# A change to a kernel

A Trainium2 kernel in raw Bass. Each change is traced through the code before it is run; then its result is given, and at the end why.

## The inputs

From the reference program:

~~~python
D_MODEL = 2048
BATCH = 1
SEQ = 512
DEPTH = 1
DEC_BATCH = 8
DEC_SEQ = 1
PAST_LEN = 2048
PAGE_SIZE = 128
WINDOWS = (128, 512, 2048)
DILATIONS = (1, 4, 16)
N_GROUPS = 3
A_HEADS = 8
A_HEAD_DIM = 128
A_QKV = N_GROUPS * A_HEADS * A_HEAD_DIM
A_WIDTH = A_HEADS * A_HEAD_DIM
R_HEADS = 8
R_KEY_DIM = 256
R_VAL_DIM = 256
R_QK = R_HEADS * R_KEY_DIM
R_WIDTH = R_HEADS * R_VAL_DIM
R_CHUNK = 128
PLE_DIM = 256
EPS = 1e-6
SPLITS = (A_QKV, A_QKV, A_QKV, A_WIDTH, R_QK, R_QK, R_WIDTH, R_WIDTH, D_MODEL, D_MODEL)
N_IN = 3 * A_QKV + A_WIDTH + 2 * R_QK + 2 * R_WIDTH + 2 * D_MODEL
kernel_name = 'hybrid_dilated_attn_retention_step'
_drawn_inputs = setup_inputs
def setup_inputs(seed: int = 0) -> dict:
    key = jax.random.key(seed)
    ks = jax.random.split(key, 20)
    f32 = jnp.float32
    def nrm(k, shape, scale):
        return scale * jax.random.normal(k, shape, f32)
    def win_shape(w):
        return (DEPTH, DEC_BATCH, min(w, PAST_LEN), 2, A_HEADS, A_HEAD_DIM)
    return {
        'x_prompt': nrm(ks[0], (BATCH, SEQ, D_MODEL), 1.0),
        'x_sample': nrm(ks[1], (DEC_BATCH, DEC_SEQ, D_MODEL), 1.0),
        'cache_win0': nrm(ks[2], win_shape(WINDOWS[0]), 1.0),
        'cache_win1': nrm(ks[3], win_shape(WINDOWS[1]), 1.0),
        'cache_win2': nrm(ks[4], win_shape(WINDOWS[2]), 1.0),
        'state_ret': nrm(ks[5], (DEPTH, DEC_BATCH, R_HEADS, R_KEY_DIM, R_VAL_DIM), 0.25),
        'p_prompt': nrm(ks[6], (DEPTH, BATCH, SEQ, PLE_DIM), 1.0),
        'p_sample': nrm(ks[7], (DEPTH, DEC_BATCH, DEC_SEQ, PLE_DIM), 1.0),
        'g_pre': 1.0 + nrm(ks[8], (DEPTH, D_MODEL), 0.02),
        'w_in': nrm(ks[9], (DEPTH, D_MODEL, N_IN), D_MODEL ** -0.5),
        'g_ret': 1.0 + nrm(ks[10], (DEPTH, R_WIDTH), 0.02),
        'w_a_out': nrm(ks[11], (DEPTH, A_WIDTH, D_MODEL), A_WIDTH ** -0.5),
        'w_r_out': nrm(ks[12], (DEPTH, R_WIDTH, D_MODEL), R_WIDTH ** -0.5),
        'w_o': nrm(ks[13], (DEPTH, D_MODEL, D_MODEL), D_MODEL ** -0.5),
        'g_post': 1.0 + nrm(ks[14], (DEPTH, D_MODEL), 0.02),
        'w_ple_gate': nrm(ks[15], (DEPTH, D_MODEL, D_MODEL), D_MODEL ** -0.5),
        'w_ple_proj': nrm(ks[16], (DEPTH, PLE_DIM, D_MODEL), PLE_DIM ** -0.5),
    }
def setup_inputs(seed=0):
    import zlib
    import numpy as np
    out = dict(_drawn_inputs(seed))
    spreads = {}
    factors = {}
    for name, (base, spread) in spreads.items():
        noise = np.random.default_rng([zlib.crc32(name.encode()), seed]).standard_normal(out[name].shape)
        drawn = base * np.exp(spread * noise) if base else spread * noise
        out[name] = __import__('jax').numpy.asarray(drawn.astype(out[name].dtype))
    for name, factor in factors.items():
        out[name] = (out[name] * factor).astype(out[name].dtype)
    return out
~~~

## The kernel

This version passes the check below. Parts that the changes do not touch are left out, as marked.

~~~python
from contextlib import ExitStack
import numpy as np
import concourse.bass as bass
from concourse import mybir
from concourse.alu_op_type import AluOpType as ALU
F32 = mybir.dt.float32
F32R = mybir.dt.float32r
ACT = mybir.ActivationFunctionType
AX = mybir.AxisListType
P = 128
D = 2048
KD = D // P
T = 512
TB = T // P
NS = 8
TC = T + NS
HC = TC // 2
H = 8
G = 3
# ... lines 20 to 23 left out
NK = 128
RK = 256
PLE = 256
EPS = 1e-6
# ... lines 28 to 40 left out
class Count:
    def __init__(self, units, starts=None):
        self.units, self.n = units, dict(starts or {})
    def due(self, s, skip=0):
        self.n[id(s)] = self.n.get(id(s), 0) + 1 + skip
        return self.units.get(id(s), 1) * self.n[id(s)]
    def skip(self, s, n=1):
# ... lines 48 to 51 left out
    def add(self, name, bank):
        self.per_bank[bank] += 1
        self.of.setdefault(name, []).append(self.per_bank[bank])
class FillsRead:
    def __init__(self, fills):
        self.fills, self.n = fills, {}
    def due(self, name):
        self.n[name] = self.n.get(name, -1) + 1
        return self.fills.of[name][self.n[name]]
EIGHT = 8
# ... lines 62 to 68 left out
AHEAD = 3
class Pair:
    def __init__(self, mode, w, cols, first, nth):
        self.mode, self.w, self.cols, self.first, self.nth = mode, w, cols, first, nth
        self.n = len(OPS[mode])
        self.sums = 0
def build(nc, x_prompt, x_sample, cache0, cache1, cache2, state, p_prompt, p_sample, g_pre, w_in, g_ret,
# ... lines 76 to 87 left out
    def sem(name):
        return stack.enter_context(nc.semaphore(name))
# ... lines 90 to 93 left out
    def add_pair(mode, w, cols):
        first = pairs[-1].first + pairs[-1].n if pairs else 0
# ... lines 96 to 121 left out
    U = stack.enter_context(nc.sbuf_tensor("moving", [P, 2, KD, TC], F32R))
    W = stack.enter_context(nc.sbuf_tensor("weights", [P, AHEAD, 2, EIGHT, P], F32R))
    raw = stack.enter_context(nc.sbuf_tensor("raw_weights", [P, 2, 8, 2, P], F32))
    ident = stack.enter_context(nc.sbuf_tensor("ident", [P, P], F32))
    one = stack.enter_context(nc.sbuf_tensor("one", [P, P], F32))
    mean_rk = stack.enter_context(nc.sbuf_tensor("mean_rk", [P, P], F32))
    mean_d = stack.enter_context(nc.sbuf_tensor("mean_d", [P, P], F32))
    small = stack.enter_context(nc.sbuf_tensor("small", [P, 256], F32))
# ... lines 130 to 132 left out
    zs = stack.enter_context(nc.sbuf_tensor("sampled", [P, ZT * NS], F32))
# ... lines 134 to 144 left out
    acc = stack.enter_context(nc.psum_tensor("acc", [P, 2, 2, 512], F32))
    aux = stack.enter_context(nc.psum_tensor("aux", [P, 4, 512], F32))
# ... lines 147 to 149 left out
    eps = small[:, 120:121]
# ... lines 151 to 155 left out
    rdiag = zs[:, 0:(TB + 1) * P].rearrange("p (t c) -> p t c", t=TB + 1)
# ... lines 157 to 170 left out
    xT = t(KD, TC)
    rstd, utmp = t(TC), t(4, TC)
    x_nat, xs_nat = [x_rows[:, n, :] for n in range(TB)], x_rows[:, TB, :]
# ... lines 174 to 203 left out
    NR = H * NS
# ... lines 205 to 212 left out
    t = carve(2 * 2 * TC)
    X = t(8, TC)
    sg_in, tmp = t(2, TC), t(TC)
    p_rows = t(2 * TC)
    projected_6 = t(6, TC)
    p_nat, ps_nat = p_rows[:, 0:TB * PLE].rearrange("p (t c) -> p t c", t=TB), t(PLE)
    pT = [turned[:, n] for n in range(2)]
    projected = [*(merged_projected[:, KD + n, :] for n in range(8)), *(projected_6[:, n, :] for n in range(6)),
                 p_rows[:, 0:TC], p_rows[:, TC:2 * TC]]
    sqb, sqsum, nrs = sg_in, tmp, sg_in[:, 0, :]
    outT, sgt, etmp = X[:, 0:2, :], X[:, 2, :], X[:, 3, :]
    onat, outS = X[:, 4:6, 0:T], X[:, 6, 0:KD * NS]
    osr = M[:, 0:4, :]
    row_ms, row_r, row_n = small[:, 160:165], small[:, 168:173], small[:, 176:181]
    def sems(name, n):
        return [sem(f"{name}{i}") for i in range(n)]
# ... lines 229 to 234 stand in the diff
    s_whi = sem("weights_hi")
    s_wready = sem("weights_ready")
    s_hused = sem("weights_hi_used")
    s_used = sem("weights_used")
    s_bankfree = sem("first_bank_free")
    s_proj = sem("projected_tile_done")
    s_accfree = sems("acc_free", 2)
    s_read = sem("partial_sums_copied")
    s_read7 = sem("seventh_product_read")
    s_full = sems("aux_full", 4)
    s_free = sems("aux_free", 4)
    s_xt = sem("xT_ready")
# ... lines 247 to 252 stand in the diff
    s_mov = sem("moving_ready")
    s_block = sem("moving_blocks_combined")
    s_vhi = sem("combined_hi")
    s_comb = sem("combined_ready")
    s_xtst = sem("xT_stored")
# ... lines 258 to 342 left out
    UNITS = {id(s): 16 for s in [s_vrowst, s_const, s_dist, s_decay, s_xtst, s_yast, s_stst, s_ytst, s_rowst,
# ... lines 344 to 357 left out
        half, x = OPS[p.mode][n]
# ... lines 359 to 380 left out
        half, x = OPS[p.mode][n]
# ... lines 382 to 396 left out
    for p in pairs:
# ... lines 398 to 402 left out
        for half_m, n in LAST_READ[p.mode].items():
            last_read[unit(p, *half_m)] = p.first + n
# ... lines 405 to 415 left out
    NEAR = [(b, kb) for kb in range(TB) for b in range(kb, min(kb + 2, TB))]
    TURN_BANK = (1, 2, 0, 1)
    def near_col(b, kb):
        return 0 if b == 0 else (2 * b - 1) * P + (kb - b + 1) * P
    fills = Fills()
# ... lines 421 to 431 stand in the diff
            if read_until[p.nth, u] >= 0:
                sp.wait_ge(s_wready, read_until[p.nth, u] + 1)
            if p.mode == "P":
                rows = w_proj[0][m * P:(m + 1) * P, half * 8 * P:(half + 1) * 8 * P]
                sp.dma_start(raw[:, half, :, m, :], rows.rearrange("p (n c) -> p n c", c=P)).then_inc(s_wload[u], 16)
                return
            if p.mode == "Q":
                r0 = ((p.nth - WG) * 2 + half) * 4 * P
                sp.dma_start(raw[:, half].rearrange("p (k a) m c -> p k (a m c)", a=2),
# ... lines 441 to 443 left out
            rows = p.w[0][r0:r0 + 8 * P].rearrange("(k p) c -> p k c", p=P)
            sp.dma_start(chunk(p, half, m), rows[:, :, p.cols[m]:p.cols[m] + P]).then_inc(s_wload[u], 16)
        to_copy = iter([(g, b, c) for g in (2, 1, 0) for b in range(NS) for c in range((1, 4, 16)[g])])
        for p in pairs:
# ... lines 448 to 450 left out
            if q == WA:
                sp.wait_ge(s_svfree, 1 + NS)
                sp.wait_ge(s_ytfree, H + 1)
                sp.wait_ge(s_stfree, H + 1)
                for n in range(H):
                    sp.dma_start(X[:, n, 0:T], y_scr[n]).then_inc(s_yin[n], 16)
            if q == WR:
                for slot in range(2):
                    sp.wait_ge(s_rnewst[slot], 16 * QB * 2 * H)
                sp.dma_start(p_nat, p_prompt[0, 0].rearrange("(t p) c -> p t c", p=P)).then_inc(s_xload[5], 16)
                sp.dma_start(ps_nat[0:NS, :], p_sample[0, :, 0, :]).then_inc(s_xload[5], 16)
# ... lines 462 to 472 left out
        sp.wait_ge(s_copy, 16 * N_COPIES)
        sp.wait_ge(s_osrow, 1)
        sp.dma_start(y_sample.rearrange("b o (q c) -> (b o) q c", q=4), osr[0:NS, :, 0:T]).then_inc(s_osst, 16)
        sp.wait_ge(s_osst, 16)
    @block.tensor
    def _(pe):
        count = Count(UNITS)
        halfcols = [(0, HC), (HC, TC)]
        passes = [(0, 0), (0, 1), (1, 0)]
        def moving(first, half):
            a, b = halfcols[half]
            return lambda up, kk: U[:, up, first + kk, a:b]
        def combined(n):
            return lambda up, kk: V[:, up, n, kk, :]
        def product(g, m, half, mov, start, stop):
            out = acc[:, m, half, 0:HC]
            pe.wait_ge(s_whi, g + 1)
# ... lines 490 to 493 left out
            mm.then_inc(s_hused, 1)
            pe.wait_ge(s_wready, g + 1)
            for kk in range(EIGHT):
                mm = pe.matmul(out, W[:, g % AHEAD, 1, kk, :], mov(0, kk), start=False, stop=(stop and kk == EIGHT - 1),
                               skip_group_check=True)
            mm.then_inc(s_used, 1)
        def both_halves(g, m, first, start, stop, tiles_due=None):
            pe.wait_ge(s_whi, g + 1)
            for kk in range(EIGHT):
                if tiles_due:
                    pe.wait_ge(s_mov, tiles_due[first + kk])
# ... lines 505 to 508 left out
            mm.then_inc(s_hused, 1)
            pe.wait_ge(s_wready, g + 1)
# ... lines 511 to 514 left out
            mm.then_inc(s_used, 1)
        def acc_ready(m):
            pe.wait_ge(s_accfree[m], count.due(s_accfree[m]))
        def strassen_pair(p, hooks):
            g, first = p.first, p.sums == 0
            def run(n):
                for f in hooks.get(n, ()):
# ... lines 522 to 524 left out
            if first:
                pe.wait_ge(s_accfree[0], 1 + p.nth)
            else:
                pe.wait_ge(s_bankfree, p.sums)
            product(n, 0, 1, moving(0, 0), True, False)
            n = run(1)
            acc_ready(0)
            if first:
# ... lines 533 to 535 left out
            acc_ready(1)
            if first:
                pe.wait_ge(s_comb, 8)
            product(n, 1, 1, moving(0, 1), True, False)
            n = run(3)
            pe.wait_ge(s_read, 3 * p.sums + 1)
            product(n, 0, 1, combined(0), False, True)
            n = run(4)
            pe.wait_ge(s_read, 3 * p.sums + 2)
            product(n, 1, 1, moving(8, 1), False, True)
            n = run(5)
            pe.wait_ge(s_read7, p.sums + 1)
# ... lines 548 to 553 stand in the diff
            seen = set()
            for n, (half, m) in enumerate(OPS[p.mode]):
                for f in hooks.get(n, ()):
                    f()
                if first_of[m]:
                    acc_ready(m)
                left[m] -= 1
                both_halves(g + n, m, at[half], first_of[m], left[m] == 0, None if half in seen else due)
# ... lines 562 to 591 stand in the diff
            for tb in range(TB):
                mm = pe.transpose(aux[:, 3, tb * P:(tb + 1) * P], src[:, tb * P:(tb + 1) * P], ident[:])
            mm.then_inc(s_full[3], 1)
            fills.add("head rows", 3)
        def scores_far(g):
            pe.wait_ge(s_free[g], count.due(s_free[g]))
# ... lines 598 to 601 left out
            fills.add(f"far {g}", g)
        def scores_near(half):
# ... lines 604 to 612 left out
            fills.add(f"near {half}", bank)
# ... lines 614 to 636 left out
        def values():
            pe.wait_ge(s_vnat, count.due(s_vnat, skip=2))
            pe.wait_ge(s_pt, count.due(s_pt, skip=3))
            pe.wait_ge(s_free[3], count.due(s_free[3]))
            for kb in range(TB):
                a, z = kb * P, min(kb + 2, TB) * P
                pe.matmul(aux[:, 3, a:z], v_nat[:, 0, kb, :], sc_near[:, 2 * a:2 * a + z - a], start=(kb == 0), stop=False,
                          skip_group_check=True)
            mine = aux[:, 3, :].rearrange("p (a r) -> p r a", r=RES)
            for g in (1, 2):
                for r in range(RES):
                    mm = pe.matmul(mine[:, r], v_nat[:, g, r, :], sc_far[:, r, g - 1, :], start=False,
                                   stop=(g == 2 and r == RES - 1), skip_group_check=True)
            mm.then_inc(s_full[3], 1)
            fills.add("values", 3)
        def row_turn():
            pe.wait_ge(s_zcopy, count.due(s_zcopy))
            pe.wait_ge(s_free[2], count.due(s_free[2]))
            pe.transpose(aux[0:9 * NS, 2, 0:P], zh, ident[:]).then_inc(s_full[2], 1)
            fills.add("rows", 2)
        attention_tail = {2: [row_turn, lambda: head_rows(vT[:, 0, :], 0)], 4: [lambda: prob_turn(0), lambda: prob_turn(1)],
                          5: [lambda: prob_turn(2), lambda: prob_turn(3)], 6: [values]}
        for h in range(H):
            hooks = [
# ... lines 661 to 664 left out
                {1: [lambda: head_rows(kT[:, 0, :], 2)], 2: [lambda: scores_near(0), lambda: scores_near(1)],
                 3: [lambda: head_rows(kT[:, 1, :], 0)]},
                {**({} if h else {0: [lambda: scores_far(1)]}), 1: [lambda: head_rows(kT[:, 2, :], 1)], 2: [lambda: scores_far(2)]},
                {2: [lambda: head_rows(vT[:, 0, :], 0)], 4: [exchange, lambda: head_rows(vT[:, 1, :], 0)]},
            ]
            for j in range(5):
# ... lines 671 to 678 stand in the diff
                mm = pe.transpose(aux[:, bank, tb * P:(tb + 1) * P], src[:, j, tb * P:(tb + 1) * P], ident[:])
            mm.then_inc(s_full[bank], 1)
            fills.add("k rows" if src is rk else "v rows", bank)
        def key_rows(j):
            pe.wait_ge(s_zT, count.due(s_zT, 0 if j else 2))
            ret_rows(rk, j, j)
        def ret_scores(bank, *blocks):
# ... lines 686 to 693 left out
            fills.add("ret scores", bank)
        def ret_values(half):
            if half == 0:
                pe.wait_ge(s_sm, count.due(s_sm, skip=3))
                pe.wait_ge(s_vn, count.due(s_vn, skip=1))
# ... lines 699 to 704 left out
            fills.add("ret values", half)
        def ret_state():
            pe.wait_ge(s_ks, count.due(s_ks, skip=1))
# ... lines 708 to 722 left out
        def vrow_turn():
            pe.wait_ge(s_zT, count.due(s_zT, 1))
            pe.wait_ge(s_free[2], count.due(s_free[2]))
            pe.transpose(aux[0:2 * NS, 2, 0:P], zh[:, 0:2 * NS], ident[:]).then_inc(s_full[2], 1)
# ... lines 727 to 784 left out
        for h in range(H):
            hooks = [
# ... lines 787 to 813 left out
        def square_means():
# ... lines 815 to 818 left out
            pe.matmul(aux[:, 1, 0:HC], mean_d[:], sqsum[:, HC:TC], start=True, stop=True).then_inc(s_full[0], 1)
# ... lines 820 to 824 left out
        for j in range(4):
            g = pairs[PL].first + j
            pe.wait_ge(s_whi, g + 1)
            pe.wait_ge(s_wready, g + 1)
# ... lines 829 to 838 left out
            pe.drain().then_inc(s_hused, 1)
            pe.sem_inc(s_used, 1)
# ... lines 841 to 849 left out
        def first_four():
# ... lines 851 to 854 left out
            for part_of in range(2):
                p = pairs[WG + part_of]
                for n, (c, a) in enumerate(OPS["Q"]):
                    g = p.first + n
                    pe.wait_ge(s_whi, g + 1)
                    for kk in range(4):
                        k = 8 * part_of + 4 * c + kk
                        if a == 0:
                            pe.wait_ge(s_mov, 3 * KD + H + k + 1)
# ... lines 864 to 868 left out
                    mm.then_inc(s_hused, 1)
                    pe.wait_ge(s_wready, g + 1)
# ... lines 871 to 876 left out
                    mm.then_inc(s_used, 1)
        def sample_out_turn(q):
# ... lines 879 to 881 left out
            for n in range(4):
                mm = pe.transpose(aux[0:NS, bank, n * P:(n + 1) * P], outS[:, (4 * q + n) * NS:(4 * q + n + 1) * NS], ident[:])
            mm.then_inc(s_full[bank], 1)
            fills.add(f"sample out {q}", bank)
        first_four()
        for i in range(2, KD // 2):
# ... lines 888 to 891 left out
            plain_pair(pairs[WG + i], mine)
# ... lines 893 to 896 left out
    def _(act):
        count, filled = Count(UNITS), FillsRead(fills)
        def hi(g):
            if g >= N_ALL:
                return
            p, n = op_of[g]
            if g >= AHEAD:
                act.wait_ge(s_wready, g - AHEAD + 1)
                act.wait_ge(s_hused, g - AHEAD + 1)
            for u in units_read(p, n):
                act.wait_ge(s_wload[u], loads_due[p.nth, u])
            if p.mode == "S" and 1 <= n <= 4:
# ... lines 909 to 949 stand in the diff
            g = p.first
# ... lines 951 to 957 stand in the diff
                        act.wait_ge(s_accfree[1], 1 + p.nth)
                    i, m = {0: (1, 0), 2: (0, 1), 3: (2, 0)}[n]
                    act.activation(part[:, i, :], acc[:, m, 1, 0:HC], ACT.Copy, scale=scale_of(p)).then_inc(s_read, 1)
        def scale_of(p):
            return RK ** -0.5 if RET <= p.nth < GATE and (p.nth - RET) % 4 == 1 else 1.0
        def rows_copy(dst, ready, free, due):
            act.wait_ge(s_full[3], filled.due("head rows"))
            act.wait_ge(free, due)
            act.activation(dst, aux[:, 3, :].rearrange("p (t c) -> p t c", t=TB), ACT.Copy).then_inc(s_free[3], 1)
            act.drain().then_inc(ready, 1)
        def exps(layout):
            act.wait_ge(s_max, count.due(s_max))
            far = sc_far.rearrange("p r g c -> p r (g c)")
            for b in range(TB):
                c = far[:, b] if layout else sc_near[:, near_col(b, max(b - 1, 0)):near_col(b, b) + P]
                act.activation(c, c, ACT.Exp, bias=stat[:, layout, 0, b:b + 1], scale=HD ** -0.5,
                               accum_out=stat[:, layout, 1, b:b + 1])
# ... lines 975 to 981 left out
        def prob_copy(m):
            bank = TURN_BANK[m]
            act.wait_ge(s_full[bank], filled.due(f"probs {m}"))
# ... lines 985 to 989 left out
            act.activation(dst, turned_probs, ACT.Copy).then_inc(s_free[bank], 1)
# ... lines 991 to 1018 left out
        def combine_hi(r):
            for i, (n, b) in enumerate(COMBINED):
                act.wait_ge(s_block, 3 * r + i + 1)
                act.activation(V[:, 0, n, 4 * r:4 * r + 4], block_of[:, b], ACT.Copy).then_inc(s_vhi, 1)
        def first_hi():
            act.wait_ge(s_used, pairs[2].first + 3)
            for r in range(2):
                act.wait_ge(s_block, 3 * r + 1)
                act.activation(U[:, 0, 4 * r:4 * r + 4, HC:TC], first_t[:, r], ACT.Copy).then_inc(s_vhi, 1)
        for h in range(H):
            hooks = [
# ... lines 1030 to 1038 left out
        def scaled_states(slot, h):
            act.wait_ge(s_rst[slot], count.due(s_rst[slot], skip=2 * QB - 1))
            a = r_st[:, slot].rearrange("p b j e -> p (b j e)")
            act.activation(a, a, ACT.Copy, scale=gam[:, h:h + 1]).then_inc(s_rgam, 1)
        def ret_gate(h):
            act.wait_ge(s_pre, count.due(s_pre, skip=1))
# ... lines 1045 to 1047 left out
        def sample_exps():
            act.wait_ge(s_smax, 1)
            act.activation(srow[0:NR], srow[0:NR], ACT.Exp, bias=negmax[0:NR, 0:1], scale=HD ** -0.5,
                           accum_out=den[0:NR, 0:1])
# ... lines 1052 to 1058 left out
        def scaled_keys(d, h):
# ... lines 1060 to 1062 left out
            for tb in range(TB):
                a = act.activation(ks[:, tb, d * P:(d + 1) * P], aux[:, d, tb * P:(tb + 1) * P], ACT.Copy,
                                   scale=kdec[:, h * TB + tb:h * TB + tb + 1])
# ... lines 1066 to 1114 left out
        def act_ret_head(h):
            hooks = [
# ... lines 1117 to 1198 left out
        def norm_std():
# ... lines 1200 to 1202 left out
            act.wait_ge(s_full[0], filled.due("norm"))
            act.activation(nrs[:, 0:HC], aux[:, 0, 0:HC], ACT.Sqrt, bias=eps[:, 0:1]).then_inc(s_free[0], 1)
            act.activation(nrs[:, HC:TC], aux[:, 1, 0:HC], ACT.Sqrt, bias=eps[:, 0:1]).then_inc(s_free[1], 1)
            act.drain().then_inc(s_std, 1)
        def h_tile(n):
            act.wait_ge(s_h, n + 1)
            act.activation(U[:, 0, n, :], M[:, n, :], ACT.Copy).then_inc(s_uhi, 1)
# ... lines 1210 to 1225 left out
        def ple_out(slot):
            act.wait_ge(s_full[slot], filled.due(f"out {slot}"))
            act.wait_ge(s_ofree[slot], count.due(s_ofree[slot]))
            act.activation(onat[:, slot, :], aux[:, slot, :], ACT.Copy).then_inc(s_free[slot], 1)
            act.drain().then_inc(s_onat, 1)
        def sample_rows_out(q):
            bank = 2 + q % 2
            act.wait_ge(s_full[bank], filled.due(f"sample out {q}"))
            act.activation(osr[0:NS, q, 0:T], aux[0:NS, bank, :], ACT.Copy).then_inc(s_free[bank], 1)
        def ple_gate(t):
            i, j = divmod(t, 2)
            act.wait_ge(s_used, pairs[WG + i].first + 2 * (j + 1) if i > 1 else pairs[WG + 1].first + 3 + i)
            if t:
                act.wait_ge(s_out, t)
            if i == 1:
                act.activation(halves(sgt), aux[:, 2 * j:2 * j + 2, 0:HC], ACT.Sigmoid).then_inc(s_free[2 * j], 1)
                act.drain().then_inc(s_free[2 * j + 1], 1)
            else:
                act.activation(halves(sgt), acc[:, j, :, 0:HC], ACT.Sigmoid).then_inc(s_accfree[j], 1)
# ... lines 1245 to 1264 left out
    def _(dve):
        count, filled = Count(UNITS), FillsRead(fills)
        def lo(g):
            if g >= N_ALL:
                return
            p, n = op_of[g]
            if g >= AHEAD:
                dve.wait_ge(s_used, g - AHEAD + 1)
            dve.wait_ge(s_whi, g + 1)
            dve.tensor_tensor(slot(g, W[:, g % AHEAD, 1]), source(g), slot(g, W[:, g % AHEAD, 0]).bitcast(F32),
                              ALU.subtract).then_inc(s_wready, 1)
            if p.mode == "S":
                weight_sums(p, n)
        def weight_sums(p, n):
            first, other = chunk(p, 0, 1), chunk(p, 0, 0)
            if n == 0:
                dve.wait_ge(s_wload[unit(p, 0, 0)], loads_due[p.nth, unit(p, 0, 0)])
                dve.tensor_tensor(first, first, other, ALU.subtract).then_inc(s_sum, 1)
                dve.wait_ge(s_wload[unit(p, 1, 0)], loads_due[p.nth, unit(p, 1, 0)])
                dve.tensor_tensor(other, other, chunk(p, 1, 0), ALU.add).then_inc(s_sum, 1)
            if n == 1:
                dve.tensor_tensor(first, chunk(p, 1, 0), first, ALU.subtract).then_inc(s_sum, 1)
            if n == 3:
                dve.wait_ge(s_wload[unit(p, 1, 1)], loads_due[p.nth, unit(p, 1, 1)])
                dve.tensor_tensor(first, chunk(p, 1, 1), first, ALU.subtract).then_inc(s_sum, 1)
        dve.sem_inc(s_skfree, 1)
        dve.sem_inc(s_svhalf, 1)
        dve.sem_inc(s_rhalf, 2)
        dve.memset(small[:, 184:256], 0.0)
        dve.sem_inc(s_sqadd, 2)
        dve.memset(mean_rk[:], 1.0 / RK)
        dve.memset(one[:], 1.0)
        dve.memset(eps, EPS)
# ... lines 1298 to 1331 stand in the diff
            if m < KD:
                dve.scalar_tensor_tensor(out=utmp[:, m % 4, :], in0=xT[:, m, :], scalar=gpre[:, m:m + 1], in1=rstd,
                                         op0=ALU.mult, op1=ALU.mult).then_inc(s_u, 1)
            n = m - 2
            if n >= 0:
                dve.wait_ge(s_uhi, count.due(s_uhi))
# ... lines 1338 to 1343 stand in the diff
            if other_part is None:
                return dve.tensor_copy(out, bank)
            return dve.scalar_tensor_tensor(out=out, in0=bank, scalar=scale, in1=other_part, op0=ALU.mult, op1=ALU.add)
        PARTS = {(0, 0): 2, (0, 1): 0, (1, 0): 1, (1, 1): 2}
        def evict(p, m, half, tile, scale=1.0):
            dst, order, sampled, _ = tile
            bank = acc[:, m, half, 0:HC]
            more = part[:, PARTS[m, half], :] if p.mode == "S" else None
            if half == 0:
                out = in_residue_order(dst[:, 0:T])[:, 0:HC // RES] if order else dst[:, 0:HC]
                return put(out, bank, more, scale, order)
            n = HC - NS
            if order:
                a = put(in_residue_order(dst[:, 0:T])[:, HC // RES:P], bank[:, 0:n],
                        None if more is None else more[:, 0:n], scale, True)
            else:
                a = put(dst[:, HC:TC], bank, more, scale, False)
            if sampled is not None:
                a = put(sampled, bank[:, n:HC], None if more is None else more[:, n:HC], scale, False)
            return a
        def tile_ready(p, m, tile, scale=1.0):
            if p.mode != "S":
                evict(p, m, 1, tile)
            evict(p, m, 0, tile, scale).then_inc(s_accfree[m], 1)
            dve.drain().then_inc(tile[3], 1)
        def steps(p, tiles, hooks, scale=1.0):
            g, s = p.first, p.sums
            for n in range(p.n):
                if p.mode == "S":
                    if n == 3:
                        dve.wait_ge(s_read, 3 * s + 2)
                        dve.scalar_tensor_tensor(out=part[:, 0, :], in0=acc[:, 0, 0, 0:HC], scalar=scale, in1=part[:, 0, :],
                                                 op0=ALU.mult, op1=ALU.add).then_inc(s_read7, 1)
                    if n == 4:
                        dve.wait_ge(s_read, 3 * s + 3)
                        dve.wait_ge(s_read7, s + 1)
                        evict(p, 0, 1, tiles[0], scale).then_inc(s_bankfree, 1)
                    if n == 5:
                        dve.wait_ge(s_used, g + 5)
                        evict(p, 1, 1, tiles[1], scale)
                    if n == 6:
                        dve.wait_ge(s_used, g + 6)
                        tile_ready(p, 0, tiles[0], scale)
                elif tiles and n == 3:
                    for m in range(2):
                        dve.wait_ge(s_used, g + 3 + m if p.mode == "F" else g + 2 + 2 * m)
# ... lines 1390 to 1392 left out
                if p.mode == "S" and n == 6:
                    dve.wait_ge(s_used, g + 7)
# ... lines 1395 to 1424 left out
        def masked_far(g, h):
            bank = g
            tab = dist[:, (g + 1) * P:(g + 2) * P].rearrange("p (o c) -> p o c", o=1)
            dve.wait_ge(s_full[bank], filled.due(f"far {g}"))
            dve.scalar_tensor_tensor(out=sc_far[:, :, g - 1, :], in0=tab.broadcast_to([P, RES, P]),
                                     scalar=nslope[:, h + g * H:h + g * H + 1],
                                     in1=aux[:, bank, :].rearrange("p (r c) -> p r c", r=RES),
                                     op0=ALU.mult, op1=ALU.add).then_inc(s_free[bank], 1)
        def masked_near(half, h):
            bank = 2 - 2 * half
            dve.wait_ge(s_full[bank], filled.due(f"near {half}"))
# ... lines 1436 to 1501 left out
        for h in range(H):
            def gate_buffer(h=h):
                dve.wait_ge(s_yafree, h + 1)
            hooks = [
# ... lines 1506 to 1567 left out
        def weighted(buf, g, i):
            rows = s_v[:, buf].rearrange("p (h d) -> p h d", h=H)
# ... lines 1570 to 1658 left out
        def ret_head(h):
            def state_stored():
                dve.wait_ge(s_stfree, 1 + h)
            hooks = [
# ... lines 1663 to 1735 left out
        def ret_unit(i, j):
            dve.wait_ge(s_used, pairs[WR + i].first + 2 * (j + 1))
            dve.wait_ge(s_sgin[j], count.due(s_sgin[j]))
            dve.drain()
            dve.tensor_tensor(halves(tmp), acc[:, j, :, 0:HC], halves(sg_in[:, j, :]), ALU.mult).then_inc(s_accfree[j], 1)
# ... lines 1741 to 1744 left out
        def moving_lo(n, src, at):
            dve.wait_ge(s_uhi, count.due(s_uhi))
            dve.tensor_tensor(U[:, 1, at, :], src[:, n, :], U[:, 0, at, :].bitcast(F32), ALU.subtract).then_inc(s_mov, 1)
# ... lines 1748 to 1768 left out
        def turned_input():
# ... lines 1770 to 1775 left out
            dve.tensor_tensor(pT[1][:, :, T:TC], aux[:, 1, 0:2 * NS].rearrange("p (n c) -> p n c", n=2),
                              pT[0][:, :, T:TC].bitcast(F32), ALU.subtract).then_inc(s_free[1], 1)
# ... lines 1778 to 1786 left out
        def normed_tile(n):
            dve.scalar_tensor_tensor(out=M[:, n, :], in0=M[:, n, :], scalar=gpost[:, n:n + 1], in1=nrs,
                                     op0=ALU.mult, op1=ALU.mult).then_inc(s_mr, 1)
# ... lines 1790 to 1801 left out
        def ple_unit(i, j):
# ... lines 1803 to 1805 left out
            if i:
                dve.wait_ge(s_full[j], filled.due(f"out {j}"))
            dve.tensor_tensor(outT[:, j, :], etmp, M[:, 2 * i + j, :], ALU.add).then_inc(s_out, 1)
            dve.drain()
            a = dve.tensor_copy(outS[:, (2 * i + j) * NS:(2 * i + j + 1) * NS], outT[:, j, T:TC])
# ... lines 1811 to 1825 left out
    def _(pool):
        count = Count(UNITS)
        pool.sem_inc(s_begun, 1)
        for q in [*s_sgfree, *s_kfree, *s_vfree, s_yafree, s_stfree, s_ytfree, s_rowfree, s_vrowfree, *s_ofree]:
            pool.sem_inc(q, 1)
        def store(dst, src, stored, free=None):
            pool.dma_start(dst, src).then_inc(stored, 16)
            pool.wait_ge(stored, count.due(stored))
# ... lines 1834 to 1840 stand in the diff
        pool.dma_start(small[:, 72:104], c_kdec).then_inc(s_const, 16)
        pool.dma_start(gam, c_gamma).then_inc(s_const, 16)
        pool.wait_ge(s_xt, 2)
        for n in range(KD):
            pool.dma_start(xt_scr[n], xT[:, n, :]).then_inc(s_xtst, 16)
# ... lines 1846 to 1861 left out
        def rows_out(kv, g, h):
# ... lines 1863 to 1865 left out
            rows = "(t p) k h d -> p t k (h d)" if g == 0 else "(p t) k h d -> p t k (h d)"
            dst = winp[g][0, 0].rearrange(rows, p=P)[:, :, kv, h * HD:(h + 1) * HD]
# ... lines 1868 to 1943 left out
        def gate_store(i):
            pool.wait_ge(s_sg, count.due(s_sg))
            n0 = 2 * (i // 2)
# ... lines 1947 to 2016 left out
        def tile_out(i, j):
            pool.wait_ge(s_onat, count.due(s_onat))
            dst = y_prompt[0].rearrange("(t p) c -> p t c", p=P)[:, :, (2 * i + j) * P:(2 * i + j + 1) * P]
            rows = onat[:, j, :].rearrange("p (t c) -> p t c", t=TB)
# ... lines 2021 to 2030 left out
def constants():
    ident = np.eye(P, dtype=np.float32)
# ... lines 2033 to 2048 left out
    bias = np.zeros((H, NS, G, NK + 1))
# ... lines 2050 to 2079 left out
~~~

## The check

Each version is built for the chip and then run in the instruction-level simulator with its race detector on. The run must end, and the outputs must be finite and agree with the reference within bounds. A version can fail by a data race, a semaphore race, a deadlock, NaN or inf, wrong values, a read of memory that it has not written, or a refusal by the build. The simulator fills memory that was never written with NaN and refuses most reads of bytes that still belong to an earlier tile.

## Change 1, to the kernel above

~~~diff
--- before.py
+++ after.py
@@ -229,6 +229,7 @@
     s_begun = sem("program_begun")
     s_ident = sem("identity_loaded")
     s_const = sem("consts_loaded")
+    s_gpre = sem("input_norm_weights_loaded")
     s_xload = sems("x_loaded", 6)
     s_wload = sems("weights_loaded", 4)
     s_sum = sem("weight_sums_ready")
@@ -247,6 +248,7 @@
     s_sq = sem("squares_ready")
     s_rowsq = sem("row_sums_ready")
     s_diag = sem("rstd_diagonals_ready")
+    s_spread = sem("rstd_spread_over_partitions")
     s_std = sem("std_ready")
     s_u = sem("u_plain_ready")
     s_uhi = sem("moving_hi")
@@ -421,11 +423,10 @@
     block = stack.enter_context(nc.Block())
     @block.sync
     def _(sp):
+        sp.dma_start(ident[:], c_ident).then_inc(s_ident, 16)
+        sp.dma_start(xs_nat[0:NS, :], x_sample[:, 0, :]).then_inc(s_xload[4], 16)
         for tb in range(TB):
             sp.dma_start(x_nat[tb], x_prompt[0, tb * P:(tb + 1) * P, :]).then_inc(s_xload[tb], 16)
-            if tb == 0:
-                sp.dma_start(ident[:], c_ident).then_inc(s_ident, 16)
-        sp.dma_start(xs_nat[0:NS, :], x_sample[:, 0, :]).then_inc(s_xload[4], 16)
         sp.wait_ge(s_begun, 1)
         def load(p, half, m):
             u = unit(p, half, m)
@@ -548,6 +549,29 @@
             product(n, 0, 0, combined(2), False, True)
             n = run(6)
             product(n, 1, 0, moving(8, 0), True, True)
+        def first_pair(p):
+            for m in range(2):
+                acc_ready(m)
+            for half in range(2):
+                g = p.first + 2 * half
+                for m in range(2):
+                    pe.wait_ge(s_whi, g + m + 1)
+                for kk in range(EIGHT):
+                    pe.wait_ge(s_mov, EIGHT * half + kk + 1)
+                    for m in range(2):
+                        for up in range(2):
+                            for c in range(2):
+                                mm = pe.matmul(acc[:, m, c, 0:HC], W[:, (g + m) % AHEAD, 0, kk, :], moving(EIGHT * half, c)(up, kk),
+                                               start=(half == 0 and kk == 0 and up == 0), stop=False, skip_group_check=True)
+                        if kk == EIGHT - 1:
+                            mm.then_inc(s_hused, 1)
+                for m in range(2):
+                    pe.wait_ge(s_wready, g + m + 1)
+                    for kk in range(EIGHT):
+                        for c in range(2):
+                            mm = pe.matmul(acc[:, m, c, 0:HC], W[:, (g + m) % AHEAD, 1, kk, :], moving(EIGHT * half, c)(0, kk),
+                                           start=False, stop=(half == 1 and kk == EIGHT - 1), skip_group_check=True)
+                    mm.then_inc(s_used, 1)
         def plain_pair(p, hooks, at=(0, 8), due=None):
             g, first_of = p.first, [True, True]
             left = [sum(o[1] == m for o in OPS[p.mode]) for m in range(2)]
@@ -562,30 +586,27 @@
                 first_of[m] = False
                 seen.add(half)
         pe.wait_ge(s_ident, 16)
-        fill = 0
-        for tb in range(TB):
-            pe.wait_ge(s_xload[tb], count.due(s_xload[tb]))
-            for n0 in range(0, KD, 4):
-                pe.wait_ge(s_free[fill % 4], count.due(s_free[fill % 4]))
-                for n in range(4):
-                    mm = pe.transpose(aux[:, fill % 4, n * P:(n + 1) * P],
-                                      x_nat[tb][:, (n0 + n) * P:(n0 + n + 1) * P], ident[:])
-                mm.then_inc(s_full[fill % 4], 1)
-                fills.add(f"x{fill % 4}", fill % 4)
-                fill += 1
         pe.wait_ge(s_xload[4], count.due(s_xload[4]))
         pe.wait_ge(s_free[0], count.due(s_free[0]))
         for n in range(KD):
             mm = pe.transpose(aux[:, 0, n * NS:(n + 1) * NS], xs_nat[0:NS, n * P:(n + 1) * P], ident[0:NS, 0:NS])
         mm.then_inc(s_full[0], 1)
         fills.add("xs", 0)
+        for tb in range(TB):
+            pe.wait_ge(s_xload[tb], count.due(s_xload[tb]))
+            for q in range(4):
+                pe.wait_ge(s_free[q], count.due(s_free[q]))
+                for n in range(4):
+                    mm = pe.transpose(aux[:, q, n * P:(n + 1) * P], x_nat[tb][:, (4 * q + n) * P:(4 * q + n + 1) * P], ident[:])
+                mm.then_inc(s_full[q], 1)
+                fills.add(f"x {tb} {q}", q)
         pe.wait_ge(s_diag, 1)
-        pe.wait_ge(s_free[0], count.due(s_free[0]))
-        pe.wait_ge(s_free[1], count.due(s_free[1]))
-        for tb in range(TB):
-            pe.matmul(aux[:, 0, tb * P:(tb + 1) * P], one[:], rdiag[:, tb, :], start=True, stop=True)
-        pe.matmul(aux[:, 1, 0:NS], one[0:NS, :], rdiag[0:NS, TB, 0:NS], start=True, stop=True).then_inc(s_full[0], 1)
-        fills.add("rstd", 0)
+        pe.matmul(acc[:, 1, 0, 0:NS], one[0:NS, :], rdiag[0:NS, 0, 0:NS], start=True, stop=True)
+        for tb in range(TB - 1):
+            mm = pe.matmul(acc[:, 1, 1, tb * P:(tb + 1) * P], one[:], rdiag[:, tb + 1, :], start=True, stop=True)
+        mm.then_inc(s_spread, 1)
+        pe.wait_ge(s_diag, 2)
+        pe.matmul(acc[:, 1, 1, (TB - 1) * P:T], one[:], rdiag[:, TB, :], start=True, stop=True).then_inc(s_spread, 1)
         def head_rows(src, nth_skip):
             pe.wait_ge(s_zT, count.due(s_zT, nth_skip))
             pe.wait_ge(s_free[3], count.due(s_free[3]))
@@ -671,8 +692,10 @@
                 p = pairs[ATT + 5 * h + j]
                 if p.mode == "S":
                     strassen_pair(p, hooks[j])
+                elif p.mode == "F":
+                    first_pair(p)
                 else:
-                    plain_pair(p, hooks[j], due={k: k + 1 for k in range(KD)} if j == 0 else None)
+                    plain_pair(p, hooks[j])
         def ret_rows(src, j, bank):
             pe.wait_ge(s_free[bank], count.due(s_free[bank]))
             for tb in range(TB):
@@ -909,41 +932,50 @@
                 act.wait_ge(s_sum, 4 * p.sums + n)
             act.activation(slot(g, W[:, g % AHEAD, 0]), source(g), ACT.Copy).then_inc(s_whi, 1)
         act.sem_inc(s_accfree[0], 1)
-        act.sem_inc(s_accfree[1], 1)
         for b in range(4):
             act.sem_inc(s_free[b], 1)
         act.wait_ge(s_begun, 2)
         junk = U[:, 1, 12:16, 0:T]
+        def squares(rows, col, n=P):
+            act.activation(junk[0:n], rows[0:n].rearrange("p (n c) -> p n c", n=4), ACT.Square, accum_out=row_ms[0:n, col:col + 1])
+        def row_roots(a, z):
+            act.drain()
+            act.activation(row_r[:, a:z], row_ms[:, a:z], ACT.Sqrt, scale=1.0 / D, bias=eps[:, 0:1])
+            act.drain().then_inc(s_rowsq, 1)
+        def x_copy(tb, q):
+            act.wait_ge(s_full[q], filled.due(f"x {tb} {q}"))
+            act.activation(xT[:, 4 * q:4 * q + 4, tb * P:(tb + 1) * P], aux[:, q, :].rearrange("p (n c) -> p n c", n=4),
+                           ACT.Copy).then_inc(s_free[q], 1)
+        act.activation(row_r[:, 0:1], eps, ACT.Sqrt)
+        act.wait_ge(s_xload[4], 16)
+        squares(xs_nat, 0, NS)
         for tb in range(TB):
             act.wait_ge(s_xload[tb], 16)
             act.drain()
-            act.activation(junk, x_nat[tb].rearrange("p (n c) -> p n c", n=4), ACT.Square,
-                           accum_out=row_ms[:, tb:tb + 1])
-            for q in range(4):
-                if q % 2 == 0:
-                    act.wait_ge(s_full[q], filled.due(f"x{q}"))
-                    act.activation(xT[:, 4 * q:4 * q + 4, tb * P:(tb + 1) * P],
-                                   aux[:, q, :].rearrange("p (n c) -> p n c", n=4), ACT.Copy).then_inc(s_free[q], 1)
-        act.wait_ge(s_xload[4], 16)
-        act.drain()
-        act.activation(junk[0:NS], xs_nat[0:NS].rearrange("p (n c) -> p n c", n=4), ACT.Square,
-                       accum_out=row_ms[0:NS, TB:TB + 1])
-        act.drain()
-        act.activation(row_r, row_ms, ACT.Sqrt, scale=1.0 / D, bias=eps[:, 0:1])
-        act.drain().then_inc(s_rowsq, 1)
-        act.wait_ge(s_full[0], filled.due("xs"))
-        act.activation(xT[:, :, T:TC], aux[:, 0, 0:P].rearrange("p (n c) -> p n c", n=KD), ACT.Copy).then_inc(s_free[0], 1)
+            squares(x_nat[tb], tb + 1)
+            if tb == TB - 2:
+                row_roots(0, TB)
+            if tb < TB - 1:
+                x_copy(tb, 3)
+        row_roots(TB, TB + 1)
+        x_copy(TB - 1, 2)
+        x_copy(TB - 1, 3)
         act.drain().then_inc(s_xt, 1)
-        for g in range(AHEAD):
-            hi(g)
-        act.wait_ge(s_xt, count.due(s_xt, skip=1))
-        act.wait_ge(s_full[0], filled.due("rstd"))
-        act.activation(rstd[:, 0:T], aux[:, 0, :], ACT.Copy).then_inc(s_free[0], 1)
-        act.activation(rstd[:, T:TC], aux[:, 1, 0:NS], ACT.Copy).then_inc(s_free[1], 1)
+        hi(0)
+        act.wait_ge(s_spread, 1)
+        act.activation(rstd[:, T:TC], acc[:, 1, 0, 0:NS], ACT.Copy)
+        act.activation(rstd[:, 0:T - P], acc[:, 1, 1, 0:T - P], ACT.Copy)
+        act.wait_ge(s_spread, 2)
+        act.activation(rstd[:, T - P:T], acc[:, 1, 1, T - P:T], ACT.Copy).then_inc(s_accfree[1], 1)
         act.drain().then_inc(s_std, 1)
+        hi(1)
         for n in range(KD):
             act.wait_ge(s_u, count.due(s_u))
             act.activation(U[:, 0, n, :], utmp[:, n % 4, :], ACT.Copy).then_inc(s_uhi, 1)
+            if n == 5:
+                hi(2)
+            if n == 12:
+                hi(3)
         def zs_tile(tile):
             return zs[:, tile * NS:(tile + 1) * NS]
         def steps(p, hooks):
@@ -951,7 +983,8 @@
             for n in range(p.n):
                 for f in hooks.get(n, ()):
                     f()
-                hi(g + n + AHEAD)
+                if g + n:
+                    hi(g + n + AHEAD)
                 if p.mode == "S" and n in (0, 2, 3):
                     act.wait_ge(s_used, g + n + 1)
                     if n == 0:
@@ -1298,34 +1331,41 @@
         dve.memset(row_ms, 1.0)
         dve.wait_ge(s_begun, 1)
         dve.drain().then_inc(s_begun, 1)
-        for tb in range(TB):
-            for q in range(4):
-                if q % 2 == 1:
-                    dve.wait_ge(s_full[q], filled.due(f"x{q}"))
-                    dve.tensor_copy(xT[:, 4 * q:4 * q + 4, tb * P:(tb + 1) * P],
-                                    aux[:, q, :].rearrange("p (n c) -> p n c", n=4)).then_inc(s_free[q], 1)
-        dve.wait_ge(s_rowsq, 1)
-        dve.tensor_scalar(row_ms, row_ms, 1.0 / D, EPS, ALU.mult, ALU.add)
-        dve.reciprocal(row_r, row_r)
-        dve.drain()
-        dve.tensor_tensor(row_n, row_r, row_r, ALU.mult)
-        dve.drain()
-        dve.tensor_tensor(row_n, row_n, row_ms, ALU.mult)
-        dve.drain()
-        dve.tensor_scalar(row_n, row_n, -0.5, 1.5, ALU.mult, ALU.add)
-        dve.drain()
-        dve.tensor_tensor(row_r, row_r, row_n, ALU.mult)
-        dve.drain()
+        def x_copy(tb, q):
+            dve.wait_ge(s_full[q], filled.due(f"x {tb} {q}"))
+            dve.tensor_copy(xT[:, 4 * q:4 * q + 4, tb * P:(tb + 1) * P],
+                            aux[:, q, :].rearrange("p (n c) -> p n c", n=4)).then_inc(s_free[q], 1)
+        def row_rstd(a, z):
+            dve.wait_ge(s_rowsq, count.due(s_rowsq))
+            ms, r, n = row_ms[:, a:z], row_r[:, a:z], row_n[:, a:z]
+            dve.tensor_scalar(ms, ms, 1.0 / D, EPS, ALU.mult, ALU.add)
+            dve.reciprocal(r, r)
+            dve.drain()
+            dve.tensor_tensor(n, r, r, ALU.mult)
+            dve.drain()
+            dve.tensor_tensor(n, n, ms, ALU.mult)
+            dve.drain()
+            dve.tensor_scalar(n, n, -0.5, 1.5, ALU.mult, ALU.add)
+            dve.drain()
+            dve.tensor_tensor(r, r, n, ALU.mult)
+            dve.drain()
+            for c in range(a, z):
+                rows, k = (NS, NS) if c == 0 else (P, P)
+                dve.tensor_scalar(rdiag[0:rows, c, 0:k], ident[0:rows, 0:k], row_r[0:rows, c:c + 1], None, ALU.mult)
+            dve.drain().then_inc(s_diag, 1)
+        dve.wait_ge(s_full[0], filled.due("xs"))
+        dve.tensor_copy(xT[:, :, T:TC], aux[:, 0, 0:P].rearrange("p (n c) -> p n c", n=KD)).then_inc(s_free[0], 1)
         dve.wait_ge(s_ident, 16)
-        for tb in range(TB):
-            dve.tensor_scalar(rdiag[:, tb, :], ident[:], row_r[:, tb:tb + 1], None, ALU.mult)
-        dve.tensor_scalar(rdiag[0:NS, TB, 0:NS], ident[0:NS, 0:NS], row_r[0:NS, TB:TB + 1], None, ALU.mult)
-        dve.drain().then_inc(s_diag, 1)
+        for tb in range(TB - 1):
+            for q in range(3):
+                x_copy(tb, q)
+        row_rstd(0, TB)
+        row_rstd(TB, TB + 1)
+        x_copy(TB - 1, 0)
+        x_copy(TB - 1, 1)
         dve.drain().then_inc(s_xt, 1)
-        for g in range(AHEAD):
-            lo(g)
         dve.wait_ge(s_std, count.due(s_std))
-        dve.wait_ge(s_const, 6 * 16)
+        dve.wait_ge(s_gpre, 16)
         for m in range(KD + 2):
             if 4 <= m < KD:
                 dve.wait_ge(s_mov, count.due(s_mov))
@@ -1338,6 +1378,9 @@
                 dve.wait_ge(s_u, count.due(s_u))
                 dve.tensor_tensor(U[:, 1, n, :], utmp[:, n % 4, :], U[:, 0, n, :].bitcast(F32),
                                   ALU.subtract).then_inc(s_mov, 1)
+            if m in (6, 8, 12):
+                lo((6, 8, 12).index(m))
+        dve.wait_ge(s_const, 5 * 16)
         def put(out, bank, other_part, scale, order):
             if order:
                 bank, other_part = by_residue(bank), None if other_part is None else by_residue(other_part)
@@ -1834,7 +1877,7 @@
             if free is not None:
                 pool.sem_inc(free, 1)
         with nc.allow_non_contiguous_dma("small per-feature vectors"):
-            pool.dma_start(small[:, 0:16], g_pre[0].rearrange("(n p) -> p n", p=P)).then_inc(s_const, 16)
+            pool.dma_start(small[:, 0:16], g_pre[0].rearrange("(n p) -> p n", p=P)).then_inc(s_gpre, 16)
             pool.dma_start(small[:, 16:32], g_post[0].rearrange("(n p) -> p n", p=P)).then_inc(s_const, 16)
             pool.dma_start(small[:, 32:48], g_ret[0].rearrange("(n p) -> p n", p=P)).then_inc(s_const, 16)
         pool.dma_start(small[:, 48:72], c_slope).then_inc(s_const, 16)
~~~

### Trace

1. Hunks in order.
- New semaphores `s_gpre` and `s_spread`.
- SP: `ident` and `xs_nat` load before the four `x_nat` blocks.
- PE: new `first_pair` for mode "F", on `acc`, `W[g % AHEAD]`, `s_whi`, `s_mov`, `s_hused`, `s_wready`, `s_used`.
- PE: the "xs" fill comes first; fills are named "x tb q" in bank q; the rstd spread moves to `acc[:, 1]`, gated by `s_diag` 1 and 2, signalled on `s_spread`.
- PE: "F" is dispatched to `first_pair`, without hooks.
- ACT: the initial `s_accfree[1]` increment goes; `squares`, `row_roots`, `x_copy`; a warm-up Sqrt; `hi(0..3)` are spread out.
- ACT `steps`: `hi(3)` is skipped at `g + n == 0`.
- DVE: `x_copy`, `row_rstd`, new `rdiag` columns, `s_gpre` wait.
- DVE: `lo(0..2)` at m = 6, 8, 12; `s_const` wait is 5*16.
- Pool: the `g_pre` load signals `s_gpre`.

2. `s_const`. The printed loads after the change are `g_post`, `g_ret`, `c_slope`, `c_kdec`, `c_gamma`: five, so 80 is the full count. Other waits on `s_const` could sit in lines left out. `gpre` is read after `dve.wait_ge(s_gpre, 16)`.

3. Aux banks. Bank 0 fills: xs = 1, then tb 0..3 = 2..5. Banks 1..3: 1..4. Every fill has one reader: DVE takes xs, q 0..2 for tb 0..2, and q 0, 1 for tb 3; ACT takes q 3 for all tb and q 2 for tb 3. Each copy increments `s_free[q]` once, so the counts stay paired with `count.due`. The removed "rstd" fill takes along its two `s_free` waits, two increments and one `s_full[0]`. Balanced.

4. Cycle in the prologue? DVE `row_rstd(TB, TB + 1)` needs `s_rowsq` 2, which ACT gives after `x_copy(2, 3)` and the squares of tb 3. PE's fill "x 2 3" needs only ACT's `x_copy(1, 3)`. PE's tb 3 fills need the tb 2 copies, all issued earlier. The `s_diag` waits come after every transpose. No cycle here.

5. `row_ms`, `row_r`. ACT writes `row_ms` columns 0..3, then `row_roots(0, 4)` drains and signals. DVE works in place on columns 0:4 while ACT writes column 4: disjoint elements. `rdiag[:, c]` for c = 1..4 maps to tb = c - 1, and PE reads `rdiag[:, tb + 1]` and `rdiag[:, TB]`; c = 0 is the sample block. The mapping agrees. The warm-up `activation(row_r[:, 0:1], eps, Sqrt)` reads `eps` after `s_begun` 2, and the drain in `row_roots` orders the later write.

6. `junk` rewrites. `squares(xs_nat, 0, NS)` and each later `squares` are separated by `act.drain()` inside the tb loop. `U[:, 0]` writes touch other bytes; DVE's `U[:, 1, 12..15]` writes follow `s_uhi`, long after the drains.

7. `s_xt`. ACT's wait for 2 is removed. ACT no longer needs it for `xT`, which it does not read. DVE reads `xT` after `s_std`, which ACT raises after its own drained `x_copy` calls. Pool still waits for 2, the full count. Does `hi(0)` or `utmp` alias `x_rows`? The carve lines are left out. `utmp` writes follow `s_std`, hence `s_spread` 2, whose matmul is issued after all transposes and completes after them, MATMULs finishing in order per the Trainium skill, "TensorE: Matmul & The Clock Gate".

8. The weight ring. `hi(0)` and `hi(1)` precede the U loop; `hi(2)` follows U5. `hi(3)` after U12 waits for `s_wready` 1 and `s_hused` 1. `lo(0)` runs at m = 6. `s_hused` 1 needs `s_mov` 8, given at m = 9 (n = 7), which needs U7. All precede U12. DVE at m = 14 needs U12 only, then blocks on U13 until `hi(3)` is issued. `lo(1)` (m = 8) needs `s_whi` 2 and `lo(2)` (m = 12) needs `s_whi` 3, both available. PE half 1, g = 2, needs `s_whi` 4 and `s_mov` 9..16, and reads slots 2 and 0. Slot 0's upper part was freed by `s_hused` 1. `lo(3)` waits for `s_used` 1 and PE then waits for `s_wready` 4; the line calling it in DVE `steps` is left out. ACT's `hi(4)` needs `s_wready` 2 and `s_hused` 2, both met in half 0. The `moving` order `half * 8` with ops (half, m) fits DVE's `g + 3 + m` for "F". `start` is true once per bank (m, c). No deadlock in the printed lines.

9. PSUM banks of the spread. `acc` is [P, 2, 2, 512] fp32, so `acc[:, 1, 0]` is bank 2 and `acc[:, 1, 1]` is bank 3, 2 KiB each. PE writes columns 0:384 of bank 3, raises `s_spread` 1, waits for `s_diag` 2, then writes `acc[:, 1, 1, (TB - 1) * P:T]`, columns 384:512 of the same bank, on all 128 partitions. ACT, after `act.wait_ge(s_spread, 1)`, reads `acc[:, 1, 1, 0:T - P]` from bank 3, all partitions.

10. Is that read ordered with the last matmul? The matmul waits only for `s_diag` 2, from DVE, which depends on `s_rowsq` 2; ACT raises that before the read. The read itself carries no `then_inc`, and PE does not wait for it before the last matmul. In the other direction the read waits only for `s_spread` 1. Before it ACT passed `x_copy(3, 3)` and `hi(0)`, whose waits concern transposes issued earlier and `s_wload`; none implies the last matmul is done. The two accesses are unordered. The Trainium skill, "PSUM — Partial Sum Buffer", states that two engines on one bank and quadrant collide even at disjoint columns, and that guards go by bank, not address. The old code read the bank only after all four matmuls. This is a PE write against an ACT read in bank 3.

11. Data values there. The `start=True` of the last matmul clears bits, not data, so columns 0:384 keep their sums. The bank 2 read follows `s_spread` 1, raised by a later matmul, and is safe.

12. `s_accfree[1]`. Its first increment now comes from the last `rstd` copy; `first_pair` waits for 1 through `acc_ready(1)` before writing banks 2 and 3. The earlier two copies carry no increment of their own, but `s_mov` 1 descends from the drained `s_std`, which covers them. Totals equal the old ones.

13. Weighing. Counts, indices and the weight ring hold in the printed lines. The dropped hooks for j = 0 depend on lines left out. The one fault shown is step 10: the missing order exists on every schedule, and real overlap in time is possible rather than certain. It lies in the prologue, so it is met first. The forecast is a PSUM bank conflict reported as a data race; a pass remains possible if only byte overlap is flagged.

Verdict before the run: it fails with a data race (chance of passing: 36 in 100).

### Result

The version failed with a data race.

~~~text
PsumBankConflict: PSUM bank conflict (core 0): PE WRITE(acc) and the earlier Activation READ(acc) both use PSUM bank 3, partitions 0-31, and nothing orders them: the earlier instruction is Activation instruction #16 and engine PE is only synchronized with Activation instructions through #11.
Prior Instruction I-25652 : ACT Activation out=[dt.float32@stage_buffers_set+8320:[[12804, 128], [1, 384]]] in=[dt.float32@acc_set+1536:[[2048, 128], [1, 384]], 0, 1, 0] func=ActivationFunctionType.Copy 
Current Instruction I-1281 :  PE Matmult wait:S[rstd_diagonals_ready]>=2 out=[dt.float32@acc_set+1920:[[2048, 128], [1, 128]]] in=[dt.float32@sampled_set+512:[[1152, 128], [1, 128]], dt.float32@one_set:[[128, 128], [1, 128]]] start_tensor_calc=True stop_tensor_calc=True tile_size=(128, 128) tile_position=(0, 0)  update:S[rstd_spread_over_partitions]++1
~~~

## Trying a fix

Step 10 found this. The prior line's input `acc_set+1536`, 384 columns, is its ACT copy; the current line's output `acc_set+1920`, 128 columns, is its last matmul. The repair gives that matmul bank 0, idle until `first_pair`, keeping the early read that a later wait would lose.

~~~diff
--- before.py
+++ after.py
@@ -607,5 +607,5 @@
         mm.then_inc(s_spread, 1)
         pe.wait_ge(s_diag, 2)
-        pe.matmul(acc[:, 1, 1, (TB - 1) * P:T], one[:], rdiag[:, TB, :], start=True, stop=True).then_inc(s_spread, 1)
+        pe.matmul(acc[:, 0, 0, 0:P], one[:], rdiag[:, TB, :], start=True, stop=True).then_inc(s_spread, 1)
         def head_rows(src, nth_skip):
             pe.wait_ge(s_zT, count.due(s_zT, nth_skip))
@@ -967,5 +967,5 @@
         act.activation(rstd[:, 0:T - P], acc[:, 1, 1, 0:T - P], ACT.Copy)
         act.wait_ge(s_spread, 2)
-        act.activation(rstd[:, T - P:T], acc[:, 1, 1, T - P:T], ACT.Copy).then_inc(s_accfree[1], 1)
+        act.activation(rstd[:, T - P:T], acc[:, 0, 0, 0:P], ACT.Copy).then_inc(s_accfree[1], 1)
         act.drain().then_inc(s_std, 1)
         hi(1)
~~~

ACT's reads of banks 2 and 3 now run beside a write to bank 0 only, and its bank 0 read follows `s_spread` 2. `s_accfree[0]` is raised early, but `first_pair` waits for both `s_accfree` semaphores before its first write, so that read is covered too. No count changes. The remaining risk is a second fault later on, in the reordered weight ring or in memory shared through left-out carve lines. Chance of passing: 83 in 100.

The patched version passed the check.

The pass confirms that bank 3 was the conflict and that bank 0 may be borrowed; the patched version was not run on a chip. The patch cures the fault and gives up nothing of the change: ACT still copies 384 columns without waiting for the last matmul. The early `s_accfree[0]` increment is harmless, because `first_pair` takes both `acc_ready` waits first and `s_accfree[1]` 1 follows the bank 0 read. Moving `act.wait_ge(s_spread, 2)` above that copy would also order the pair, at the cost of the overlap.

## Why change 1 failed

The deciding rule comes from the Trainium skill, "PSUM — Partial Sum Buffer": two engines that access one bank and quadrant at the same time collide, whatever the address. On a chip an overlap would raise `PSUM_COLLISION` and could hand ACT wrong `rstd` values. The earlier kernel read its bank only after `s_full[0]`, raised by the matmul following all four.

The trace in hindsight. Steps 9 and 10 decided it and hold: one bank, disjoint columns, `s_diag` 2 the only wait between the matmul that raises `s_spread` 1 and the last matmul.

The result settles step 13's doubt: the check goes by bank, not by byte overlap. Steps 2, 7 and 8 and the dropped hooks of step 13 rested on left-out lines; the patched version keeps those parts unchanged, and its pass clears them in the simulator only. No second fault was named.

To carry over. When a PSUM fill is split into stages so that a reader starts after the first signal, map each later matmul to its 2 KiB bank and check that it waits for that read, that the read waits for it, or that it targets another bank or another quadrant; disjoint columns do not separate them. For a bank newly borrowed for this, check that its next writer waits for a signal that follows the borrowed read; where its free count is raised early, another wait has to cover that read.
